# A change to a kernel

A Trainium2 kernel in raw Bass. Each change is traced through the code before it is run; then its result is given, and at the end why.

## The inputs

From the reference program:

~~~python
D_MODEL = 1024
BATCH = 1
SEQ = 256
DEPTH = 2
N_MIXERS = 2
N_MAMBA = (DEPTH + 1) // 2
N_MOBA = DEPTH // 2
SSM_EXPAND = 2
SSM_D_INNER = SSM_EXPAND * D_MODEL
SSM_HEAD_DIM = 64
SSM_HEADS = SSM_D_INNER // SSM_HEAD_DIM
SSM_GROUPS = 8
SSM_HEADS_PER_GROUP = SSM_HEADS // SSM_GROUPS
SSM_STATE = 128
SSM_CONV = 4
SSM_CHUNK = 256
SSM_CONV_DIM = SSM_D_INNER + 2 * SSM_GROUPS * SSM_STATE
SSM_IN_DIM = SSM_D_INNER + SSM_CONV_DIM + SSM_HEADS
ATTN_HEAD_DIM = 64
ATTN_HEADS = D_MODEL // ATTN_HEAD_DIM
MOBA_BLOCK = 256
MOBA_TOPK = 3
MOBA_Q_CHUNK = 16
ALIBI_MAX_BIAS = 8.0
D_FF = 2816
RMS_EPS = 1e-6
N_CONV_LAYERS = (DEPTH + N_MIXERS - 1) // N_MIXERS
N_NSA_LAYERS = DEPTH // N_MIXERS
CONV_WIDTH = 31
N_HEADS = 16
HEAD_DIM = 64
N_KV = 4
GROUP = N_HEADS // N_KV
ROT_DIM = HEAD_DIM // 4
ROPE_THETA = 500000.0
CMP_LEN = 32
CMP_STRIDE = 16
CMP_HIDDEN = 256
SEL_LEN = 64
SEL_TOPK = 16
WINDOW = 512
Q_BLOCK = 128
FFN_CONV_WIDTH = 3
EPS = 1e-6
PROJ_COLS = sum(PROJ_SIZES)
def setup_inputs(seed=0):
    out = dict(first_inputs(seed))
    for name, value in second_inputs(seed + 1).items():
        if name != "x":
            out[name + "_2"] = value
    return out
def setup_inputs(seed=0):
    import zlib
    import numpy as np
    out = dict(_drawn_inputs(seed))
    spreads = {}
    factors = {'ssm_conv_b': 6.036,
     'ssm_d': 4.882,
     'ssm_norm_w': 2.967,
     'conv_b_pw1_2': 3.838,
     'conv_ln_b_2': 4.021,
     'nsa_q_norm_2': 8.0,
     'nsa_kc_norm_2': 8.0,
     'nsa_ks_norm_2': 8.0,
     'nsa_kw_norm_2': 8.0,
     'nsa_pe_k_2': 8.0,
     'ffn_b_dw_2': 4.318}
    for name, (base, spread) in spreads.items():
        noise = np.random.default_rng([zlib.crc32(name.encode()), seed]).standard_normal(out[name].shape)
        drawn = base * np.exp(spread * noise) if base else spread * noise
        out[name] = __import__('jax').numpy.asarray(drawn.astype(out[name].dtype))
    for name, factor in factors.items():
        out[name] = (out[name] * factor).astype(out[name].dtype)
    return out
~~~

## The kernel

This version passes the check below. Parts that the changes do not touch are left out, as marked.

~~~python
from contextlib import ExitStack
import numpy as np
import concourse.bass as bass
from concourse import mybir
F32 = mybir.dt.float32
BF16 = mybir.dt.bfloat16
F32R = mybir.dt.float32r
ALU = mybir.AluOpType
ACT = mybir.ActivationFunctionType
AX_X = mybir.AxisListType.X
P = 128
L = 256
D = 1024
KD = D // P
# ... lines 15 to 17 left out
INNER = 2048
KI = INNER // P
SH = 32
GRP = 8
HPG = SH // GRP
AH = 16
HD = 64
NB = 3
NCMP = 15
EPS = 1e-6
TRI = L + P
SLOT = 2048
RING = 6
MRING = 3
GATE_SLOT = 8
MSLOTS = 12
NMOD = 6
MOD_ORDER = list(range(8)) + list(range(12, 24)) + list(range(8, 12)) + list(range(24, 72))
FOLD_AT = (2, 4, 7)
FSLOTS = 3 * PAIRS
LAYERS = [("ffn0", FSLOTS), ("ssm", 24 + 8), ("ffn1", FSLOTS), ("ffn2", FSLOTS), ("moba", 12 + 4),
          ("ffn3", FSLOTS), ("conf", 8 + 4), ("cffn0", FSLOTS), ("nsa", 10 + 4 + 4), ("cffn1", FSLOTS)]
AT_SLOT = {}
SLOTS = 0
for _name, _n in LAYERS:
    AT_SLOT[_name] = SLOTS
# ... lines 44 to 63 left out
def constants():
# ... lines 65 to 71 left out
    tri = [(s0 + i[:, None] <= t[None, :]).astype(np.float32) for s0 in (0, P)]
    put("tri", np.concatenate([tri[0], tri[1][:, P:]], 1))
    sq = np.concatenate([1 - tri[0], (1 - tri[1])[:, P:]], 1) * np.float32(-1e30)
# ... lines 75 to 101 left out
        self.eng, self.sem, self.n, self.off = eng, sem, 0, 0
    def link(self, ins, behind=0):
        ins.then_inc(self.sem, 1)
        self.n += 1
        self.eng.wait_ge(self.sem, self.n + self.off - behind)
def build(nc, x_in, c_in, vec_in, small_in, con_in, mod_in, w_in, out):
    with ExitStack() as ctx:
        def sb(name, shape, dt=F32):
            return ctx.enter_context(nc.sbuf_tensor(name, shape, dt))
        def sem(name):
            return ctx.enter_context(nc.semaphore(name))
        ring = sb("ring", [P, RING, SLOT])
        mring = sb("mring", [P, MRING, 2, D])
# ... lines 115 to 117 left out
        ones = sb("ones", [P, P])
# ... lines 119 to 122 left out
        H = sb("H", [P, KD, L])
        rstd = sb("rstd", [P, 2 * L])
# ... lines 125 to 130 left out
        ARENA = 24000
        arena_at = nc.sbuf_base
        arena = sb("arena", [P, ARENA])
        def part(at, *shape):
            n = int(np.prod(shape))
            assert at + n <= ARENA
            v = arena[:, at:at + n]
            if len(shape) == 2:
                return v.rearrange("p (a b) -> p a b", a=shape[0])
            if len(shape) == 3:
                return v.rearrange("p (a b c) -> p a b c", a=shape[0], b=shape[1])
            return v
        def rounded(name, at, *shape):
            assert at + int(np.prod(shape)) <= ARENA
            return nc.alloc_sbuf_tensor_at(name, [P, *shape], F32R, offset=arena_at + 4 * at)
        act_buf = part(0, 2, L)
        hid_hi = rounded("hid_hi", 2 * L, 4, L)
        hid_lo = rounded("hid_lo", 6 * L, 4, L)
        H_hi = rounded("H_hi", 10 * L, KD, L)
        H_lo = nc.alloc_sbuf_tensor_at("H_lo", [P, KD, L], F32R, offset=h_at)
        SPLIT_AT = [ARENA - 2 * SLOT * i for i in (1, 2, 3)]
        w_hi = [rounded(f"w_hi{i}", a, SLOT) for i, a in enumerate(SPLIT_AT)]
        w_lo = [rounded(f"w_lo{i}", a + SLOT, SLOT) for i, a in enumerate(SPLIT_AT)]
        Z = part(0, KI, L)
        XBC = part(KI * L, 2 * KI, L)
# ... lines 156 to 176 stand in the diff
        V = part(4096, 2, D)
        O = part(6144, KD, L)
        LAG = 3
        PBUF = LAG + 1
        def pairs_of(at, n):
            return part(at, n, 2, TRI)
        PT = pairs_of(8192, 2)
        nmax = part(8192 + 4 * TRI, PBUF, 2, 2)
        psum_ = part(8192 + 4 * TRI + 4 * PBUF, PBUF, 2, 2)
        HR = nc.alloc_sbuf_tensor_at("HR", [P, KD * L + 2 * L], F32, offset=h_at)
# ... lines 187 to 192 left out
        KS = part(10130, 2, L)
        KW = part(10642, 2, L)
        KC = part(11154, 2, L)
        VC = part(11666, 2, L)
# ... lines 197 to 217 left out
        taps = part(4864, TAPS, L)
        acc = ctx.enter_context(nc.psum_tensor("acc", [P, 4, 512], F32))
        up = ctx.enter_context(nc.psum_tensor("up", [P, 2, 512], F32))
        stat = ctx.enter_context(nc.psum_tensor("stat", [P, 512], F32))
# ... lines 222 to 229 stand in the diff
            return con[:, CON[name] + a:CON[name] + b]
        ident = cs("ident", 0, P)
        vec_landed, con_landed, small_landed, x_landed = (sem(s) for s in (
            "vec_landed", "con_landed", "small_landed", "x_landed"))
        slot_landed = [sem(f"slot_landed{i}") for i in range(RING)]
        mod_landed = [sem(f"mod_landed{i}") for i in range(MRING)]
        late_landed = [sem(f"late_landed{i}") for i in range(MRING)]
        slot_done = sem("slot_done")
        lead_ready = sem("lead_ready")
        sqz_used = sem("sqz_used")
        zhi_ready = sem("zhi_ready")
        o_taken = sem("o_taken")
        ohi_ready = sem("ohi_ready")
        mod_used = sem("mod_used")
# ... lines 244 to 250 left out
        sq_ready = sem("sq_ready")
# ... lines 252 to 256 left out
        h_ready = sem("h_ready")
        pair_free = sem("pair_free")
# ... lines 259 to 268 left out
        misc_ready = sem("misc_ready")
        xt_ready = sem("xt_ready")
        misc_used = sem("misc_used")
        aux_v = sem("aux_v")
# ... lines 273 to 279 stand in the diff
        y_free = sem("y_free")
        score_ready = sem("score_ready")
        mask_done = sem("mask_done")
        max_ready = sem("max_ready")
# ... lines 284 to 324 left out
        def _(sp):
            sp.dma_start(cact[:, :], c_in).then_inc(c_landed, 16)
            sp.dma_start(vec[:, :], vec_in).then_inc(vec_landed, 16)
            def load_mod(n, m, wait):
                if wait is not None:
                    sp.wait_ge(mod_used, wait)
                sp.dma_start(mring[:, n % MRING, :, :], mod_in[m]).then_inc(mod_landed[n % MRING], 16)
# ... lines 332 to 334 left out
            sp.dma_start(con[:, :], con_in).then_inc(con_landed, 16)
            for n in range(MRING, GATE_SLOT):
                load_mod(n, n, n - MRING + 1)
            for j in range(RING):
                sp.dma_start(ring[:, j, :], w_in[j]).then_inc(slot_landed[j], 16)
            sp.dma_start(small[:, :], small_in).then_inc(small_landed, 16)
            with sp.Fori(1, SLOTS // RING) as it:
                for j in range(RING):
                    sp.wait_ge(slot_done, (it - 1) * RING + j + 1)
                    sp.dma_start(ring[:, j, :], w_in[it * RING + j]).then_inc(slot_landed[j], 16)
            sp.wait_ge(x_ready, XR["end"])
            sp.dma_start(out, X[:, :, :]).then_inc(out_stored, 16)
# ... lines 347 to 355 stand in the diff
                    pool.tensor_tensor(O_lo[:, j, :], O[:, j, :], O_hi[:, j, :].bitcast(F32), ALU.subtract).then_inc(h_ready, 1)
                units = list(units)
                per = len(units) // KD
                for u in range(len(units) + 1):
                    if u < len(units):
                        b = u % PBUF
                        pool.wait_ge(norm_ready, base["u"] + u + 1)
                        for tt, (c0, c1) in enumerate(((0, P), (P, TRI))):
                            ins = pool.tensor_tensor(Pb[b][:, :, c0:c1], Pb[b][:, :, c0:c1],
                                                     psum_[:, b, tt, :].unsqueeze(2).to_broadcast([P, 2, c1 - c0]),
                                                     ALU.mult)
                        ins.then_inc(p_ready, 1)
                    t = u - LAG - 3
                    if t >= 0 and (t + 1) % per == 0:
# ... lines 370 to 375 stand in the diff
                for tap in range(1, 31):
                    n = 30 * i + tap - 1
                    pool.wait_ge(tap_ready, 31 * i + tap + 1)
                    pool.tensor_tensor(CV[:, m, :], CV[:, m, :], taps[:, n % (TAPS - 1), :], ALU.add).then_inc(tap_added, 1)
# ... lines 380 to 382 left out
        def _(pe):
            state = dict(h=0, free=0, sq=0, misc=0, split=0, hid=0, rcp=0, presum=0, conv=0)
            mm = pe.matmul
            def landed(n, it=0):
                pe.wait_ge(slot_landed[n % RING], 16 * (n // RING + 1) + it * 16)
                return ring[:, n % RING, :]
            def sum_tiles(src, n, presum=True):
# ... lines 390 to 392 left out
                for m in range(n):
# ... lines 394 to 396 left out
                    if not presum or m:
                        pe.wait_ge(sq_ready, state["sq"])
# ... lines 399 to 482 left out
            def project_out(n0, src):
                for j in range(4):
                    w = landed(n0 + j)
                    for k in range(KD):
# ... lines 487 to 489 left out
                        for e in range(2):
                            ins = mm(acc[:, j, e * L:(e + 1) * L], w[:, k * L + e * P:k * L + (e + 1) * P],
                                     src[:, k, :], start=(k == 0 and e == 0), stop=(k == KD - 1),
                                     skip_group_check=True)
                    ins.then_inc(slot_done, 1)
            def misc_step(ins):
                ins.then_inc(misc_ready, 1)
                state["misc"] += 1
            def misc_wait():
                pe.wait_ge(misc_used, state["misc"])
            def ssm(n0):
                f0, s0 = state["free"], state["split"]
                pe.wait_ge(split_ready, s0 + 1)
                for k in range(KD):
                    state["h"] += 1
                    pe.wait_ge(h_ready, state["h"])
                    for tt in range(2):
                        dst, rows = misc[:, tt * SH:(tt + 1) * SH], slice(tt * P, (tt + 1) * P)
# ... lines 508 to 510 left out
                misc_step(ins)
                def pair_of(n, it=0):
                    pe.wait_ge(split_ready, s0 + n + 2 + it * RING)
                    if n >= 2:
                        pe.wait_ge(pair_free, f0 + n - 1 + it * RING)
                    for k in range(KD):
                        for e in range(2):
                            ins = three(up[:, n % 2, e * L:(e + 1) * L], buffer_of(n0, n % 2),
                                        slice(k * L + e * P, k * L + (e + 1) * P), H_hi_ssm[:, k, :], H_lo[:, k, :],
                                        start=(k == 0 and e == 0), stop=(k == KD - 1))
# ... lines 521 to 597 stand in the diff
                    for k in range(KI):
                        if m == 0:
                            state["h"] += 1
                            pe.wait_ge(h_ready, state["h"])
                        ins = three(acc_t(m), buffer_of(n0, 24 + m), slice(k * P, (k + 1) * P), Z_hi[:, k, :],
                                    Z_lo[:, k, :], start=(k == 0 and m % 2 == 0), stop=(k == KI - 1))
                    ins.then_inc(slot_done, 1)
                    if m == 0:
                        spread_root()
            def value_pairs(n0, count):
                for j in range(count):
                    pe.wait_ge(pair_free, state["free"] - 1)
                    w = landed(n0 + j)
                    for k in range(KD):
                        for tt in range(2):
                            ins = mm(up[:, state["free"] % 2, tt * L:(tt + 1) * L], H[:, k, tt * P:(tt + 1) * P],
                                     w[:, k * L:(k + 1) * L], start=(k == 0 and tt == 0), stop=(k == KD - 1),
                                     skip_group_check=True)
                    ins.then_inc(slot_done, 1)
                    state["free"] += 1
            def pairs(n0, count):
                for j in range(count):
                    if j >= 2:
                        pe.wait_ge(pair_free, state["free"] - 1)
                    pair(n0 + j, up[:, state["free"] % 2, :], H, first=(j == 0))
                    state["free"] += 1
            def attention(units, base, Pb, out=None):
# ... lines 625 to 627 left out
                for u in range(n + LAG + 1):
# ... lines 629 to 649 left out
                    if u >= LAG + 1:
# ... lines 651 to 655 left out
                        dst = [up[rows, a["tile"] % 2, 0:L] for e, rows in both]
# ... lines 657 to 702 left out
            def sum_tiles_plain(src):
                for i, m in enumerate(CONV_ORDER):
# ... lines 705 to 709 left out
                    ins = mm(stat[:, 0:L], ones[:, :], src[:, m, :], start=(i == 0), stop=(i == KD - 1),
                             skip_group_check=True)
# ... lines 712 to 717 left out
            def nsa(n0):
# ... lines 719 to 816 left out
                for tt in range(2):
                    for j in range(KD):
                        ins = mm(acc[:, tt, j * HD:(j + 1) * HD], Q[:, j, tt * P:(tt + 1) * P],
                                 kdiag[:, (j // 4) * HD:(j // 4 + 1) * HD], start=(j == 0), stop=True,
                                 skip_group_check=True)
# ... lines 822 to 857 left out
        def _(act):
            state = dict(x=0, h=0, xn=0, stat=0, free=0, hid=0, silu=0, dwc=0, misc=0, aux_v=0, mod=0)
            order = Chain(act, s_done)
            def root(width):
                state["stat"] += 1
                act.wait_ge(stat_ready, state["stat"])
                act.activation(rtok[:, :], stat[:, 0:2], ACT.Sqrt, scale=1.0 / width,
                               bias=eps[:, 0:1]).then_inc(root_ready, 1)
# ... lines 866 to 902 left out
            def ffn(n0, conv=False):
                high(n0, 2)
                def after(s, it):
# ... lines 906 to 918 left out
                    if f is not None:
                        act.wait_ge(pair_free, state["free"] + f + 1 + it * 4)
                        if f >= 2:
                            act.wait_ge(slot_done, n0 + 3 * (f // 2) - 1 + it * 6)
                        act.activation(hid_hi[:, f % 4, :], a, ACT.Copy).then_inc(hid_hi_ready, 1)
# ... lines 924 to 937 left out
            def ssm(n0):
                v, e, lnu, u = (soft[:, i].rearrange("p a h -> p (a h)") for i in range(4))
                f0, silu0 = state["free"], state["silu"]
                def lead(s):
                    act.wait_ge(slot_done, n0 + s + 1)
                    for t in range(2):
                        c = 2 * s + t
                        ins = act.activation(XBC[:, c, :], up[:, s % 2, t * L:(t + 1) * L], ACT.Identity,
                                             scale=v1("conv_w", 96 + c), bias=v1("conv_b", c))
                    ins.then_inc(lead_ready, 1)
                def silu(s):
                    act.wait_ge(pair_free, f0 + s + 1)
                    act.activation(XBC[:, 2 * s:2 * s + 2, :], XBC[:, 2 * s:2 * s + 2, :], ACT.Silu).then_inc(silu_ready, 1)
                aux_wait()
                act.activation(e, e, ACT.Exp).then_inc(aux_s, 1)
# ... lines 953 to 959 stand in the diff
                    else:
                        if s == 16:
                            silu(15)
                        act.wait_ge(slot_done, n0 + s + 1)
                        act.activation(Z[:, 2 * (s - 16):2 * (s - 16) + 2, :], up[:, s % 2, :].rearrange("p (a t) -> p a t", a=2),
                                       ACT.Silu).then_inc(pair_free, 1)
                    if s < 23:
# ... lines 967 to 988 stand in the diff
                for s in range(27, 32):
                    high(n0, s)
            def attention(units, base, Pb, out=None):
                n = len(list(units))
                per = n // KD
                def high_out(j):
                    act.wait_ge(o_taken, base["o"] + j + 1)
                    act.activation(O_hi[:, j, :], O[:, j, :], ACT.Copy).then_inc(ohi_ready, 1)
                for u in range(n + LAG):
                    if u >= LAG:
# ... lines 999 to 1002 left out
                        act.activation(PT[:, t % 2, :, :], acc[:, 2:4, 0:TRI], ACT.Copy).then_inc(pt_ready, 1)
                    if u < n:
                        act.wait_ge(max_ready, base["u"] + u + 1)
                        b = u % PBUF
                        for e in range(2):
                            for tt, (c0, c1) in enumerate(((0, P), (P, TRI))):
                                ins = act.activation(Pb[b][:, e, c0:c1], Pb[b][:, e, c0:c1], ACT.Exp,
                                                     bias=nmax[:, b, tt, e:e + 1], accum_out=psum_[:, b, tt, e:e + 1])
# ... lines 1011 to 1018 left out
            def evacuate(n, dst, scale=1.0):
                act.wait_ge(slot_done, n + 1)
# ... lines 1021 to 1023 left out
            def moba(n0):
                dst = [(Q[:, 2 * j:2 * j + 2, :], HD ** -0.5) for j in range(4)]
# ... lines 1026 to 1034 left out
            def conformer(n0):
                free0 = state["free"]
                todo = [(i, tap) for i in range(len(CONV_POOL)) for tap in range(31)]
                def products(count):
                    for i, tap in todo[:count]:
                        m, n = CONV_POOL[i], 30 * i + tap - 1
                        if tap == 0:
                            act.wait_ge(pair_free, free0 + m + 1)
                            act.activation(CV[:, m, :], UP[:, m, 0:L], ACT.Identity, scale=v1("w_dw", m),
                                           bias=v1("b_dw", m)).then_inc(tap_ready, 1)
# ... lines 1045 to 1050 left out
                for m in range(KD):
# ... lines 1052 to 1054 left out
                    act.activation(sgb[:, m % 2, :], up[:, state["free"] % 2, L:2 * L], ACT.Sigmoid,
                                   bias=v1("b_pw1", KD + m)).then_inc(silu_ready, 1)
# ... lines 1057 to 1066 left out
                for m in range(KD):
                    state["xn"] += 1
                    act.wait_ge(xn_ready, state["xn"])
                    act.activation(CV[:, m, :], CV[:, m, :], ACT.Silu, scale=v1("ln_g", m),
                                   bias=v1("ln_b", m)).then_inc(h_ready, 1)
                    state["h"] += 1
            def head_root(n):
                state["misc"] += 1
                act.wait_ge(misc_ready, state["misc"])
                act.activation(rstd[:, 0:n], misc[:, 0:n], ACT.Sqrt, scale=1.0 / HD,
                               bias=eps[:, 0:1]).then_inc(root_ready, 1)
            def nsa(n0):
# ... lines 1079 to 1082 left out
                dst = [Q[:, 2 * j:2 * j + 2, :] for j in range(4)] + [KS, KW, KC, VC]
                for j in range(8):
# ... lines 1085 to 1088 left out
                    if j == 6:
                        state["stat"] += 1
                        act.wait_ge(stat_ready, state["stat"])
                        act.activation(inv12, stat[:, 0:48], ACT.Sqrt, scale=1.0 / HD,
                                       bias=eps[:, 0:1]).then_inc(root_ready, 1)
# ... lines 1094 to 1154 left out
        def _(dve):
# ... lines 1156 to 1278 left out
            def ffn(n0, i=None, then=None, mod=None):
                low(n0, 2)
                links = 0 if i is None else 8
                def after(s, it):
                    f = hidden_tile(s)
                    if f is not None:
                        o, a = act_buf[:, f % 2, :], up[:, f % 2, 0:L]
                        if i is not None:
# ... lines 1287 to 1297 left out
                            dve.scalar_tensor_tensor(out=o[:, 2:L], in0=a[:, 0:L - 2], scalar=w[0], in1=o[:, 2:L],
                                                     op0=ALU.mult, op1=ALU.add).then_inc(dwc_ready, 1)
                        dve.wait_ge(silu_ready, state["silu"] + f + 1 + it * 4)
                        dve.tensor_tensor(o, o, up[:, f % 2, L:2 * L], ALU.mult).then_inc(pair_free, 1)
                    if s + 3 + 6 * (it if isinstance(it, int) else 0) < FSLOTS:
                        low(n0, s + 3, it)
                    if f is not None:
                        dve.wait_ge(hid_hi_ready, state["hid"] + f + 1 + it * 4)
                        dve.tensor_tensor(hid_lo[:, f % 4, :], o, hid_hi[:, f % 4, :].bitcast(F32),
                                          ALU.subtract).then_inc(hid_ready, 1)
# ... lines 1308 to 1327 left out
                update_ffn(n0, "gate" if i is None else "plain", then, square=i != 1)
            def misc_wait():
                state["misc"] += 1
                dve.wait_ge(misc_ready, state["misc"])
# ... lines 1332 to 1338 stand in the diff
                                       heads(v1("dt_bias", 0, SH)), ALU.add))
                dve.scalar_tensor_tensor(out=e, in0=v, scalar=-1.0, in1=v, op0=ALU.mult,
                                         op1=ALU.min).then_inc(aux_v, 1)
                dve.wait_ge(aux_s, 3)
                link(dve.tensor_scalar(u, e, 1.0, -1.0, ALU.add, ALU.add))
                link(dve.tensor_tensor(lnu, lnu, e, ALU.mult))
                link(dve.scalar_tensor_tensor(out=e, in0=u, scalar=0.0, in1=e, op0=ALU.is_equal, op1=ALU.mult))
                link(dve.tensor_scalar(u, u, 1e-30, None, ALU.max))
# ... lines 1347 to 1357 stand in the diff
                        for tap in range(1, 4):
                            for t in range(2):
                                c = 2 * s + t
                                o = XBC[:, c, tap:L]
                                ins = dve.scalar_tensor_tensor(out=o, in0=up[:, s % 2, t * L:(t + 1) * L - tap],
                                                               scalar=v1("conv_w", (3 - tap) * 32 + c), in1=o,
                                                               op0=ALU.mult, op1=ALU.add)
                                if tap == 3 and t == 1:
                                    ins.then_inc(pair_free, 1)
                                else:
                                    link(ins, behind=1)
                    else:
# ... lines 1370 to 1427 stand in the diff
                inverse_root()
                row = rstd[:, 0:L]
                link(dve.tensor_copy(row, stat[:, L:2 * L]))
                for m in range(KD):
                    if m % 2 == 0:
# ... lines 1433 to 1438 left out
                        dve.wait_ge(slot_done, n0 + 24 + m + 2)
# ... lines 1440 to 1507 left out
                    dve.scalar_tensor_tensor(out=UP[:, m, 30:30 + L], in0=up[:, state["free"] % 2, 0:L],
                                             scalar=v1("b_pw1", m), in1=sgb[:, m % 2, :], op0=ALU.add,
                                             op1=ALU.mult).then_inc(pair_free, 1)
# ... lines 1511 to 1716 left out
def kernel(x, c, norm_g, mod_w, mod_b, ffn_w_gate, ffn_w_up, ffn_w_down, ssm_w_in, ssm_conv_w, ssm_conv_b,
# ... lines 1718 to 1724 left out
    A = np.asarray
# ... lines 1726 to 1749 left out
    at = np.cumsum([0, 1024] + [256] * 6 + [48])
# ... lines 1751 to 1770 left out
    heads = [(j // 4 * 2 + half) * 4 + j % 4 for j in range(KD) for half in (0, 1)]
# ... lines 1772 to 1775 left out
        "ssm": wide(w_in[:, :, INNER:INNER + 4096]) + wide(w_in[:, :, :INNER]) + wide(ktiles(ssm_w_out[0]), P),
# ... lines 1777 to 1786 left out
    weights = np.stack([s for name, _ in LAYERS for s in stream[name]])
# ... lines 1788 to 1799 left out
~~~

## The check

Each version is built for the chip and then run in the instruction-level simulator with its race detector on. The run must end, and the outputs must be finite and agree with the reference within bounds. A version can fail by a data race, a semaphore race, a deadlock, NaN or inf, wrong values, a read of memory that it has not written, or a refusal by the build. The simulator fills memory that was never written with NaN and refuses most reads of bytes that still belong to an earlier tile.

## Change 1, to the kernel above

~~~diff
--- before.py
+++ after.py
@@ -156,21 +156,28 @@
         Z_lo = rounded("Z_lo", 0, KI, L)
         Z_hi = rounded("Z_hi", KI * L, KI, L)
         at = 3 * KI * L
-        tri_r = rounded("tri_r", at, TRI)
-        dta_hi = rounded("dta_hi", at + TRI, 2, SH)
-        dta_lo = rounded("dta_lo", at + TRI + 2 * SH, 2, SH)
-        dtT = part(at + TRI + 4 * SH, 4, SH)
-        acT = part(at + TRI + 8 * SH, 2, SH)
-        soft = part(at + TRI + 10 * SH, 4, 2, SH)
-        negA = part(at + TRI + 18 * SH, SH)
-        at += TRI + 19 * SH
+        cum_r = rounded("cum_r", at, TRI)
+        sel_r = rounded("sel_r", at + TRI, SH)
+        id_bf = nc.alloc_sbuf_tensor_at("id_bf", [P, P], BF16, offset=arena_at + 4 * (at + TRI + SH))
+        mask_bf = nc.alloc_sbuf_tensor_at("mask_bf", [P, P], BF16, offset=arena_at + 4 * (at + TRI + 3 * SH))
+        at += TRI + 5 * SH
+        dtT = part(at, 2, SH)
+        dta = part(at + 2 * SH, 2, 4 * SH)
+        nacT = part(at + 10 * SH, 2, SH)
+        soft = part(at + 12 * SH, 4, 2, SH)
+        negA = part(at + 20 * SH, SH)
+        at += 21 * SH
         H_hi_ssm = rounded("H_hi_ssm", at, KD, L)
         XT = part(at, 2, INNER)
         assert at + KD * L <= SPLIT_AT[1]
         dtw_hi = rounded("dtw_hi", 11200, KD, SH)
         dtw_lo = rounded("dtw_lo", 11456, KD, SH)
-        Wd = H.rearrange("p k t -> p (k t)")[:, 0:4 * TRI].rearrange("p (b t) -> p b t", b=4)
-        Yt = H.rearrange("p k t -> p (k t)")[:, 4 * TRI:4 * TRI + 2 * L].rearrange("p (b t) -> p b t", b=2)
+        WBUF = 3
+        Wd = part(at + 2 * INNER, WBUF, 2, TRI)
+        assert at + 2 * INNER + WBUF * 2 * TRI <= SPLIT_AT[0]
+        YBUF = 4
+        Yt = H[:, 0:YBUF, :]
+        sqz = H[:, YBUF:KD, :]
         Q = part(0, KD, L)
         K = part(2048, KD, L)
         QR = part(2048, KD, L)
@@ -222,8 +229,6 @@
         misc = ctx.enter_context(nc.psum_tensor("misc", [P, 512], F32))
         def acc_t(m):
             return acc[:, m // 2, (m % 2) * L:(m % 2 + 1) * L]
-        def sqz(m):
-            return rstd[:, (m % 2) * L:(m % 2 + 1) * L]
         def v1(name, col=0, n=1):
             return vec[:, VEC[name] + col:VEC[name] + col + n]
         def cs(name, a, b):
@@ -273,7 +278,11 @@
         aux_s = sem("aux_s")
         bc_ready = sem("bc_ready")
         cb_ready = sem("cb_ready")
-        seg_ready = sem("seg_ready")
+        sel_ready = sem("sel_ready")
+        cum_ready = sem("cum_ready")
+        xt_used = sem("xt_used")
+        zg_ready = sem("zg_ready")
+        sqz_ready = sem("sqz_ready")
         exp_ready = sem("exp_ready")
         w_ready = sem("w_ready")
         y_done = sem("y_done")
@@ -347,9 +356,10 @@
             sp.wait_ge(out_stored, 16)
         @block.gpsimd
         def _(pool):
-            for n in range(GATE_SLOT, NMOD * MSLOTS):
-                pool.wait_ge(mod_used, n - MRING + 1)
-                pool.dma_start(mring[:, n % MRING, :, :], mod_in[MOD_ORDER[n]]).then_inc(late_landed[n % MRING], 16)
+            def load_mods(n0, n1):
+                for n in range(n0, n1):
+                    pool.wait_ge(mod_used, n - MRING + 1)
+                    pool.dma_start(mring[:, n % MRING, :, :], mod_in[MOD_ORDER[n]]).then_inc(late_landed[n % MRING], 16)
             def attention(units, base, Pb, out=None):
                 def low(j):
                     pool.wait_ge(ohi_ready, base["o"] + j + 1)
@@ -370,6 +380,23 @@
                         low(t // per)
                 for j in range((len(units) - LAG - 2) // per, KD):
                     low(j)
+            def ssm(n0):
+                load_mods(GATE_SLOT, 2 * MSLOTS + MRING)
+                pool.wait_ge(con_landed, 16)
+                pool.wait_ge(slot_done, n0)
+                pool.tensor_tensor(sel_r[:, :], ident[:, 0:SH], ident[:, SH:2 * SH], ALU.add)
+                pool.tensor_copy(id_bf[:, :], ident)
+                pool.tensor_copy(mask_bf[:, :], cs("mask_sq", 0, P)).then_inc(sel_ready, 1)
+                load_mods(2 * MSLOTS + MRING, 2 * MSLOTS + 8 + MRING)
+                for m in range(KI):
+                    pool.wait_ge(y_free, m + 1)
+                    pool.tensor_tensor(Z[:, m, :], Z[:, m, :], Yt[:, m % YBUF, :], ALU.mult).then_inc(zg_ready, 1)
+                    pool.wait_ge(zg_ready, m + 1)
+                    if m >= KD - YBUF:
+                        pool.wait_ge(sqz_used, m - (KD - YBUF) + 1)
+                    pool.tensor_tensor(sqz[:, m % (KD - YBUF), :], Z[:, m, :], Z[:, m, :], ALU.mult).then_inc(sqz_ready, 1)
+            ssm(AT_SLOT["ssm"])
+            load_mods(2 * MSLOTS + 8 + MRING, NMOD * MSLOTS)
             attention(pairs_moba(), UNITS["moba"], Pb_moba)
             for i, m in enumerate(CONV_POOL):
                 pool.wait_ge(tap_ready, 31 * i + 1)
@@ -521,77 +548,81 @@
                     ins.then_inc(slot_done, 1)
                 for n in range(RING):
                     pair_of(n)
+                misc_wait()
+                tri0, tri1 = cs("tri", 0, L), cs("tri", L, TRI)
+                mm(misc[:, 0:SH], tri0[:, 0:P], dta[:, 0, 0:SH], start=True, stop=True, skip_group_check=True)
+                mm(misc[:, SH:2 * SH], tri0[:, P:L], dta[:, 0, 0:SH], start=True, stop=False, skip_group_check=True)
+                mm(misc[:, SH:2 * SH], tri1, dta[:, 1, 0:SH], start=False, stop=True, skip_group_check=True)
+                c0 = 2 * SH
+                mm(misc[:, c0:c0 + L], dta[:, 0, :], tri0, start=True, stop=False, skip_group_check=True)
+                mm(misc[:, c0 + P:c0 + L], dta[:, 1, :], tri1, start=False, stop=True, skip_group_check=True)
+                mm(misc[:, c0 + L:c0 + TRI], dta[:, 0, :], tri0[:, P:L], start=True, stop=False, skip_group_check=True)
+                misc_step(mm(misc[:, c0 + L:c0 + TRI], dta[:, 1, :], tri1, start=False, stop=True, skip_group_check=True))
                 with pe.Fori(0, 3) as it:
                     for n in range(RING, 2 * RING):
                         pair_of(n, it)
                 state["free"] += 24
                 state["split"] += 25
-                misc_wait()
-                tri0, tri1 = cs("tri", 0, L), cs("tri", L, TRI)
-                mm(misc[:, 0:SH], tri0[:, 0:P], dtT[:, 2, :], start=True, stop=True, skip_group_check=True)
-                mm(misc[:, SH:2 * SH], tri0[:, P:L], dtT[:, 2, :], start=True, stop=False, skip_group_check=True)
-                misc_step(mm(misc[:, SH:2 * SH], tri1, dtT[:, 3, :], start=False, stop=True,
-                             skip_group_check=True))
+                pe.wait_ge(sel_ready, 1)
+                pe.wait_ge(cum_ready, 1)
                 pe.wait_ge(pair_free, state["free"])
-                for j in range(8):
-                    if j >= 2:
-                        pe.wait_ge(pair_free, state["free"] - 1)
+                def transpose_x(n):
+                    if n >= 1:
+                        pe.wait_ge(xt_used, n)
                     for tt in range(2):
                         for e in range(2):
-                            ins = pe.transpose(up[:, j % 2, (2 * tt + e) * P:(2 * tt + e + 1) * P],
-                                               XBC[:, 2 * j + e, tt * P:(tt + 1) * P], ident)
+                            ins = pe.transpose(misc[:, (2 * tt + e) * P:(2 * tt + e + 1) * P],
+                                               XBC[:, 2 * n + e, tt * P:(tt + 1) * P], ident)
                     ins.then_inc(xt_ready, 1)
-                    state["free"] += 1
-                pe.wait_ge(pair_free, state["free"])
-                pe.wait_ge(aux_s, 4)
-                def y(h):
-                    pe.wait_ge(w_ready, h + 1)
-                    if h % 2 == 0 and h >= 4:
-                        pe.wait_ge(y_free, h // 2 - 1)
-                    dst = up[(h % 2) * HD:(h % 2 + 1) * HD, (h // 2) % 2, 0:L]
-                    mm(dst, XT[:, 0, h * HD:(h + 1) * HD], Wd[:, h % 4, 0:L], start=True, stop=False,
-                       skip_group_check=True)
-                    mm(dst[:, P:L], XT[:, 1, h * HD:(h + 1) * HD], Wd[:, h % 4, L:TRI], start=False, stop=True,
-                       skip_group_check=True).then_inc(y_done, 1)
-                for h in range(SH):
-                    g = h // HPG
-                    if h % HPG == 0:
-                        if g >= 2:
-                            pe.wait_ge(w_ready, HPG * (g - 1))
-                        Bg, Cg = XBC[:, KI + g, :], XBC[:, KI + GRP + g, :]
-                        mm(acc[:, 2 + g % 2, 0:L], Bg[:, 0:P], Cg, start=True, stop=True, skip_group_check=True)
-                        mm(acc[:, 2 + g % 2, L:TRI], Bg[:, P:L], Cg[:, P:L], start=False, stop=True,
-                           skip_group_check=True).then_inc(cb_ready, 1)
-                    if h >= 2:
-                        pe.wait_ge(seg_ready, h - 1)
-                    bc = acc[:, h % 2, :]
-                    mm(bc[:, 0:L], dta_hi[:, 0, h:h + 1].to_broadcast([P, P]), tri_r[:, 0:L], start=True, stop=False,
-                       skip_group_check=True)
-                    mm(bc[:, 0:L], dta_lo[:, 0, h:h + 1].to_broadcast([P, P]), tri_r[:, 0:L], start=False, stop=False,
-                       skip_group_check=True)
-                    mm(bc[:, P:L], dta_hi[:, 1, h:h + 1].to_broadcast([P, P]), tri_r[:, L:TRI], start=False,
-                       stop=False, skip_group_check=True)
-                    mm(bc[:, P:L], dta_lo[:, 1, h:h + 1].to_broadcast([P, P]), tri_r[:, L:TRI], start=False,
-                       stop=True, skip_group_check=True).then_inc(bc_ready, 1)
-                    if h >= 2:
-                        y(h - 2)
-                    if h >= 11 and h % 2:
-                        m = (h - 11) // 2
-                        state["sq"] += 1
-                        pe.wait_ge(sq_ready, state["sq"])
-                        for tt in range(2):
-                            ins = mm(stat[:, tt:tt + 1], sqz(m)[:, tt * P:(tt + 1) * P], ones[:, 0:1],
-                                     start=(m == 0 and tt == 0), stop=False, skip_group_check=True)
-                        ins.then_inc(sqz_used, 1)
-                y(SH - 2)
-                y(SH - 1)
-                for m in range((SH - 11 + 1) // 2, KI):
-                    state["sq"] += 1
-                    pe.wait_ge(sq_ready, state["sq"])
+                def y(j):
+                    pe.wait_ge(w_ready, j + 1)
+                    if j >= 2:
+                        pe.wait_ge(y_free, j - 1)
+                    dst = [up[e * HD:(e + 1) * HD, j % 2, 0:L] for e in range(2)]
+                    for e in range(2):
+                        h = 2 * j + e
+                        mm(dst[e], XT[:, 0, h * HD:(h + 1) * HD], Wd[:, j % WBUF, e, 0:L], start=True, stop=False,
+                           skip_group_check=True)
+                    for e in range(2):
+                        h = 2 * j + e
+                        ins = mm(dst[e][:, P:L], XT[:, 1, h * HD:(h + 1) * HD], Wd[:, j % WBUF, e, L:TRI], start=False,
+                                 stop=True, skip_group_check=True)
+                    ins.then_inc(y_done, 1)
+                SUM_LAG = 5
+                def square_sums(m):
+                    pe.wait_ge(sqz_ready, m + 1)
                     for tt in range(2):
-                        ins = mm(stat[:, tt:tt + 1], sqz(m)[:, tt * P:(tt + 1) * P], ones[:, 0:1], start=False,
-                                 stop=(m == KI - 1), skip_group_check=True)
+                        ins = mm(stat[:, tt:tt + 1], sqz[:, m % (KD - YBUF), tt * P:(tt + 1) * P], ones[:, 0:1],
+                                 start=(m == 0 and tt == 0), stop=(m == KI - 1), skip_group_check=True)
                     ins.then_inc(sqz_used if m < KI - 1 else stat_ready, 1)
+                for j in range(KI + 2):
+                    if j < KI:
+                        g = j // 2
+                        if j % 2 == 0:
+                            if g >= 2:
+                                pe.wait_ge(w_ready, 2 * (g - 1))
+                            Bg, Cg = XBC[:, KI + g, :], XBC[:, KI + GRP + g, :]
+                            mm(acc[:, 2 + g % 2, 0:L], Bg[:, 0:P], Cg, start=True, stop=True, skip_group_check=True)
+                            mm(acc[:, 2 + g % 2, L:TRI], Bg[:, P:L], Cg[:, P:L], start=False, stop=True,
+                               skip_group_check=True).then_inc(cb_ready, 1)
+                        for h in (2 * j, 2 * j + 1):
+                            if h >= 2:
+                                pe.wait_ge(exp_ready, h - 1)
+                            bc = acc[:, h % 2, 0:TRI]
+                            mm(bc, sel_r[:, h:h + 1].to_broadcast([P, P]), cum_r[:, :], start=True, stop=False,
+                               skip_group_check=True)
+                            for c in (0, L):
+                                ins = mm(bc[:, c:c + P], id_bf[:, :], mask_bf[:, :], start=False, stop=True,
+                                         skip_group_check=True)
+                            ins.then_inc(bc_ready, 1)
+                        if j % 2 == 0:
+                            transpose_x(j // 2)
+                    if j >= 2:
+                        y(j - 2)
+                    if j >= SUM_LAG:
+                        square_sums(j - SUM_LAG)
+                for m in range(KI + 2 - SUM_LAG, KI):
+                    square_sums(m)
                 for m in range(KD):
                     state["split"] += 1
                     pe.wait_ge(split_ready, state["split"])
@@ -953,7 +984,6 @@
                 act.activation(negA, v1("a_log", 0, SH), ACT.Exp).then_inc(aux_s, 1)
                 act.wait_ge(aux_s, 2)
                 act.activation(lnu, e, ACT.Ln, bias=ones[:, 0:1]).then_inc(aux_s, 1)
-                act.activation(tri_r[:, :], cs("tri", 0, TRI), ACT.Copy).then_inc(aux_s, 1)
                 for s in range(24):
                     if s < 16:
                         lead(s)
@@ -967,22 +997,29 @@
                         high(n0, s + 2)
                     if 1 <= s <= 15:
                         silu(s - 1)
-                state["free"] += 24 + 8
+                    if s == RING:
+                        act.wait_ge(misc_ready, 2)
+                        act.activation(cum_r[:, :], misc[:, 2 * SH:2 * SH + TRI], ACT.Copy).then_inc(aux_s, 1)
+                state["free"] += 24
                 state["silu"] += 16
-                def square(m):
-                    act.wait_ge(y_free, 0 + m + 1)
-                    if m >= 2:
-                        act.wait_ge(sqz_used, m - 1)
-                    act.activation(sqz(m), Z[:, m, :], ACT.Square).then_inc(sq_ready, 1)
+                def high_z(m):
+                    act.wait_ge(zg_ready, m + 1)
                     act.activation(Z_hi[:, m, :], Z[:, m, :], ACT.Copy, scale=v1("ssm_norm", m)).then_inc(zhi_ready, 1)
-                for h in range(SH):
-                    act.wait_ge(seg_ready, h + 1)
-                    act.activation(Wd[:, h % 4, :], Wd[:, h % 4, :], ACT.Exp).then_inc(exp_ready, 1)
-                    if h >= 6 and h % 2 == 0:
-                        square((h - 6) // 2)
-                for m in range(SH // 2 - 3, SH // 2):
-                    square(m)
-                act.wait_ge(y_done, SH)
+                act.wait_ge(cum_ready, 1)
+                for j in range(KI):
+                    if j >= WBUF:
+                        act.wait_ge(y_done, j - WBUF + 1)
+                    for e in range(2):
+                        h = 2 * j + e
+                        act.wait_ge(bc_ready, h + 1)
+                        act.activation(Wd[:, j % WBUF, e, 0:L], acc[:, h % 2, 0:L], ACT.Exp, bias=nacT[:, 0, h:h + 1])
+                        act.activation(Wd[:, j % WBUF, e, L:TRI], acc[:, h % 2, L:TRI], ACT.Exp,
+                                       bias=nacT[:, 1, h:h + 1]).then_inc(exp_ready, 1)
+                    if j >= 4:
+                        high_z(j - 4)
+                for m in range(KI - 4, KI):
+                    high_z(m)
+                act.wait_ge(y_done, KI)
                 high(n0, 25)
                 high(n0, 26)
                 root(INNER)
@@ -1332,7 +1369,7 @@
             def ssm(n0):
                 misc_wait()
                 v, e, lnu, u = (soft[:, i] for i in range(4))
-                dt, dta = dtT[:, 0:2, :], dtT[:, 2:4, :]
+                dt = dtT[:, :, :]
                 def heads(a):
                     return a.unsqueeze(1).to_broadcast([P, 2, SH])
                 link(dve.tensor_tensor(v, misc[:, 0:2 * SH].rearrange("p (a h) -> p a h", a=2),
@@ -1347,11 +1384,11 @@
                 link(dve.reciprocal(u, u))
                 link(dve.tensor_tensor(lnu, lnu, u, ALU.mult))
                 link(dve.tensor_tensor(lnu, lnu, e, ALU.add))
+                dt4 = dt.unsqueeze(2).to_broadcast([P, 2, 4, SH])
+                negA4 = negA.unsqueeze(1).unsqueeze(1).to_broadcast([P, 2, 4, SH])
                 link(dve.scalar_tensor_tensor(out=dt, in0=v, scalar=0.0, in1=lnu, op0=ALU.max, op1=ALU.add))
                 link(dve.tensor_scalar(negA, negA, -1.0, None, ALU.mult))
-                link(dve.tensor_tensor(dta, dt, heads(negA), ALU.mult))
-                link(dve.tensor_copy(dta_hi[:, :, :], dta))
-                dve.tensor_tensor(dta_lo[:, :, :], dta, dta_hi[:, :, :].bitcast(F32), ALU.subtract).then_inc(misc_used, 1)
+                dve.tensor_tensor(dta.rearrange("p a (r h) -> p a r h", r=4), dt4, negA4, ALU.mult).then_inc(misc_used, 1)
                 for s in range(24):
                     if s < 16:
                         dve.wait_ge(lead_ready, s + 1)
@@ -1370,58 +1407,50 @@
                         fold(2, s - 16)
                     if s + 2 <= 24:
                         low(n0, s + 2)
+                    if s == RING:
+                        misc_wait()
+                        dve.wait_ge(aux_s, 4)
+                        dve.tensor_scalar(nacT.rearrange("p a h -> p (a h)"), misc[:, 0:2 * SH], -1.0, None, ALU.mult)
+                        dve.tensor_tensor(cum_r[SH:2 * SH, :], misc[SH:2 * SH, 2 * SH:2 * SH + TRI],
+                                          cum_r[SH:2 * SH, :].bitcast(F32), ALU.subtract).then_inc(cum_ready, 1)
                 state["free"] += 24
                 state["silu"] += 16
-                misc_wait()
-                dve.tensor_copy(acT.rearrange("p a h -> p (a h)"), misc[:, 0:2 * SH]).then_inc(misc_used, 1)
-                dve.wait_ge(misc_used, 2)
-                dve.wait_ge(aux_s, 4)
                 state["aux_s"] += 1
-                for j in range(8):
-                    dve.wait_ge(xt_ready, j + 1)
+                def weights(j):
+                    dve.wait_ge(exp_ready, 2 * j + 2)
+                    if j % 2 == 0:
+                        dve.wait_ge(cb_ready, j // 2 + 1)
+                    cb = acc[:, 2 + (j // 2) % 2, 0:TRI].unsqueeze(1).to_broadcast([P, 2, TRI])
+                    dve.tensor_tensor(Wd[:, j % WBUF, :, :], Wd[:, j % WBUF, :, :], cb, ALU.mult).then_inc(w_ready, 1)
+                def scale_x(n):
+                    dve.wait_ge(xt_ready, n + 1)
                     dve.tensor_tensor(
-                        XT[:, :, j * L:(j + 1) * L].rearrange("p a (h c) -> p a h c", c=HD),
-                        up[:, j % 2, :].rearrange("p (a h c) -> p a h c", a=2, c=HD),
-                        dtT[:, 0:2, 4 * j:4 * j + 4].unsqueeze(3).to_broadcast([P, 2, 4, HD]),
-                        ALU.mult).then_inc(pair_free, 1)
-                state["free"] += 8
-                def weight(h):
-                    dve.wait_ge(exp_ready, h + 1)
-                    if h % HPG == 0:
-                        dve.wait_ge(cb_ready, h // HPG + 1)
-                    dve.tensor_tensor(Wd[:, h % 4, :], Wd[:, h % 4, :], acc[:, 2 + (h // HPG) % 2, 0:TRI],
-                                      ALU.mult).then_inc(w_ready, 1)
-                def gated(m):
-                    dve.wait_ge(y_done, 2 * m + 2)
-                    link(dve.scalar_tensor_tensor(out=Yt[:, m % 2, :], in0=XBC[:, m, :], scalar=v1("ssm_d", m),
-                                                  in1=up[:, m % 2, 0:L], op0=ALU.mult, op1=ALU.add))
-                    dve.tensor_tensor(Z[:, m, :], Z[:, m, :], Yt[:, m % 2, :], ALU.mult).then_inc(y_free, 1)
+                        XT[:, :, n * L:(n + 1) * L].rearrange("p a (h c) -> p a h c", c=HD),
+                        misc[:, :].rearrange("p (a h c) -> p a h c", a=2, c=HD),
+                        dtT[:, 0:2, 4 * n:4 * n + 4].unsqueeze(3).to_broadcast([P, 2, 4, HD]),
+                        ALU.mult).then_inc(xt_used, 1)
+                def skip(m):
+                    dve.wait_ge(y_done, m + 1)
+                    if m >= YBUF:
+                        dve.wait_ge(zg_ready, m - YBUF + 1)
+                    dve.scalar_tensor_tensor(out=Yt[:, m % YBUF, :], in0=XBC[:, m, :], scalar=v1("ssm_d", m),
+                                             in1=up[:, m % 2, 0:L], op0=ALU.mult, op1=ALU.add).then_inc(y_free, 1)
                 def low_z(m):
                     dve.wait_ge(zhi_ready, m + 1)
                     dve.scalar_tensor_tensor(out=Z_lo[:, m, :], in0=Z[:, m, :], scalar=v1("ssm_norm", m),
                                              in1=Z_hi[:, m, :].bitcast(F32), op0=ALU.mult,
                                              op1=ALU.subtract).then_inc(h_ready, 1)
-                for h in range(SH):
-                    dve.wait_ge(bc_ready, h + 1)
-                    if h >= 4:
-                        dve.wait_ge(y_done, h - 3)
-                    dve.scalar_tensor_tensor(out=Wd[:, h % 4, 0:L], in0=acc[:, h % 2, 0:L], scalar=acT[:, 0, h:h + 1],
-                                             in1=cs("mask_sq", 0, L), op0=ALU.subtract, op1=ALU.add)
-                    dve.scalar_tensor_tensor(out=Wd[:, h % 4, L:TRI], in0=acc[:, h % 2, P:L],
-                                             scalar=acT[:, 1, h:h + 1], in1=cs("mask_sq", L, TRI), op0=ALU.subtract,
-                                             op1=ALU.add).then_inc(seg_ready, 1)
-                    if h >= 1:
-                        weight(h - 1)
-                    if h >= 5 and h % 2:
-                        gated((h - 5) // 2)
-                    if h >= 9 and h % 2:
-                        low_z((h - 9) // 2)
-                weight(SH - 1)
-                for m in (KI - 2, KI - 1):
-                    gated(m)
-                    low_z(m - 2)
-                low_z(KI - 2)
-                low_z(KI - 1)
+                for j in range(KI + 2):
+                    if j < KI:
+                        if j % 2 == 0:
+                            scale_x(j // 2)
+                        weights(j)
+                    if j >= 2:
+                        skip(j - 2)
+                    if j >= 5:
+                        low_z(j - 5)
+                for m in range(KI - 3, KI):
+                    low_z(m)
                 state["sq"] += KI
                 low(n0, 25)
                 low(n0, 26)
~~~

### Trace

1. The hunks in order.
 - Arena: `tri_r`, `dta_hi/lo` and `acT` go. `cum_r`, `sel_r`, `id_bf`, `mask_bf`, a fourfold `dta` and `nacT` arrive. `Wd` moves to the arena with 3 buffers; `Yt` and `sqz` share `H`.
 - Semaphores: `seg_ready` goes; `sel_ready`, `cum_ready`, `xt_used`, `zg_ready`, `sqz_ready` arrive.
 - Pool: mod loads are split. A new `ssm` builds constants, gates Z and squares it.
 - PE: the cumulative sums come after pair 5. Transposes go through `misc`, scores through `sel_r`, `cum_r` and a bf16 mask, and y runs by head pairs.
 - ACT: copies `cum_r` at `s == RING`, applies Exp with bias `nacT`, runs `high_z`; it no longer squares.
 - DVE: writes `nacT` and the low rows of `cum_r`, then `weights`, `scale_x`, `skip`, `low_z`.

2. Space, in floats. `at` starts at 12288. `cum_r` ends at 12672, `sel_r` at 12704, `id_bf` (256 bytes, 64 floats) at 12768, `mask_bf` at 12832. `dtT` ends at 12896, `dta` at 13152, `nacT` at 13216, `soft` at 13472, `negA` at 13504. `H_hi_ssm` ends at 15552, under `SPLIT_AT[1]` = 15808. `XT` ends at 17600 and `Wd` adds 2304, ending at 19904, which equals `SPLIT_AT[0]`. The asserts hold with nothing to spare.

3. Do `XT` and `Wd` overwrite split buffer 1 (15808 to 19904) while it is in use? Pair 23 is its last early reader. `scale_x(0)` waits `xt_ready`, raised by PE after that pair, and ACT's Exp waits `bc_ready`, later still. Slot 25 is split only after `act.wait_ge(y_done, KI)`, and on DVE after `skip(15)`, which waits y_done 16. Ordered.

4. The sums in `misc`. Columns 0:64 hold the per-token sums and 64:448 the transposed ones, inside 512. Each `start=True` clears the bank's bits but not its data, as the Trainium skill's PSUM page states. Each accumulating matmul directly follows the start that set its columns: SH:2SH, then c0+P:c0+L, then c0+L:c0+TRI. The values stand. `dta` is ready, since `misc_wait()` needs misc_used 1, which the `dta` write raises.

5. Is the score value right? `sel_r` column h is 1 at rows h and h+32. `cum_r` row h is the rounded sum and row h+32 the remainder, because `dta` repeats heads four times. The product is high plus low. The bf16 identity adds the -1e30 mask to columns 0:128 and 256:384, the two diagonal blocks. `bias=nacT` subtracts the token's own sum, using index 0 for 0:L and 1 for L:TRI. The formula agrees.

6. Same-bank reads of `misc`: DVE waits `aux_s` 4, raised by ACT's copy, before reading. PE's first transpose waits `cum_ready` 1, after DVE's last read. Later transposes wait `xt_used`. The simultaneous-bank suspicion ends there.

7. Do pairs 0 to 6 deadlock? PE issues the sums after pair 5. ACT and DVE need misc_ready 2 only at the end of s = 6, after pair 6, which PE issues after those sums. Pool's `sel_ready` needs `slot_done` n0, met when the previous layer finishes, and mods up to n = 26. Folds at s = 16 to 23 use mods 24 to 31; the second load call supplies 27 on. No cycle appears in the printed lines; the earlier users of mods are left out.

8. Pool's loop, m = 0: waits y_free 1, writes `Z[:, 0, :]` with `zg_ready`, waits `zg_ready` 1, then reads `Z[:, 0, :]` into `sqz[:, 0, :]` with `sqz_ready`. At m = 4 it waits sqz_used 1. `Yt` reuse: `skip(4)` waits zg_ready 1, so buffer 0 has been read. `Wd` reuse: j = 3 waits y_done 1. Both are closed.

9. Who else touches Z after the gate? `Z_lo = rounded("Z_lo", 0, KI, L)` and `Z = part(0, KI, L)` share bytes: `Z_lo[:, m, :]` is `Z[:, m, :]`. `low_z(m)` waits only `dve.wait_ge(zhi_ready, m + 1)` and then overwrites these bytes. `high_z(m)` waits `act.wait_ge(zg_ready, m + 1)`, raised by the gating multiply before the square. So ACT's copy and Pool's square both start from zg_ready m+1, and DVE's write follows the copy alone.

10. Does another wait order the square first? The square of m is known complete through `sqz_ready` m+1, or through a zg_ready of m+2 by Pool order. Take m = 0: `low_z(0)` runs at DVE j = 5. Before it come `weights(5)`, needing exp_ready 12, and `skip(3)`, needing y_done 4 and no zg wait since 3 < YBUF. The scores of j = 5 on PE precede `square_sums(0)`, and y(3) in that PE trip also precedes it. ACT at j = 4 has done only `high_z(0)`. Nothing reaches sqz_ready 1.

11. A middle trip, m = 7, DVE j = 12: `skip(10)` waits zg_ready 7, `zhi_ready` 8 gives zg_ready 8; ordering needs 9. PE has passed `square_sums(6)`, so sqz_ready 7, one short. The last, m = 15: zhi_ready 16 gives zg_ready 16, and no gate 16 exists. ACT's copy of 256 elements by the ScalarE formula in the Trainium skill takes about 400 ns; Pool's two-input work runs near 2.6 cycles per element, about 555 ns plus dispatch. DVE's write can land while Pool is still reading Z[15]. The former code squared on ACT ahead of the `zhi_ready` copy on the same queue; that protection was removed. This is an unordered write against a read.

12. Remaining counts. `misc_used` now rises once in ssm against two `misc_step` calls, so a later PE `misc_wait()` would be one short; its callers in nsa are left out. DVE keeps `state["sq"] += KI` although ACT no longer raises `sq_ready`; its later use is also left out. Either could hang, but only after the ssm loop.

13. Weighing: the low-part write on DVE against Pool's square of the same Z tile has no semaphore path on any schedule, and it lies inside ssm. The stale counts come later and rest on unseen lines. The forecast is that the race detector reports the Z and `Z_lo` conflict first, with a later hang as the second possibility.

Verdict before the run: it fails with a data race (chance of passing: 5 in 100).

### Result

The version failed with a data race.

~~~text
RaceCondition: Single-core race (core 0)
WRITE(Z_lo_59) without proper synchronization with prior op READ(arena) which is Pool instruction #37, but this WRITE is only synchronized with Pool instructions through #36.
Prior Instruction I-237 :  PL TensorTensor wait:S[zg_ready]>=1 out=[dt.float32@H_set+1024:[[2048, 128], [1, 256]]] in=[dt.float32@arena_set:[[24000, 128], [1, 256]], dt.float32@arena_set:[[24000, 128], [1, 256]]] op=AluOpType.mult  update:S[sqz_ready]++1
Current Instruction I-10167 : DVE TensorScalarPtr wait:S[zhi_ready]>=1 out=[dt.float32r@Z_lo_59_set:[[4096, 128], [1, 256]]] in=[dt.float32@arena_set:[[24000, 128], [1, 256]], dt.float32@vec_set+432:[[996, 128], [1, 1]], dt.float32@Z_hi_60_set:[[4096, 128], [1, 256]]] op0=AluOpType.mult reverse0=False op1=AluOpType.subtract reverse1=False apply_transpose=False is_tensor_scalar_addr=False is_scalar_tensor_tensor=True is_tensor_tensor_scan=False negate_second_output=False  update:S[h_ready]++1
~~~

## Trying a fix

Step 9 found it: Pool #37, I-237, reads Z[:, 0, :]; DVE's I-10167, synchronized only through #36, writes Z_lo over it. `low_z` must wait `sqz_ready`. Step 12's two counts are mended too; their later use is likely, since its lines are left out.

~~~diff
--- before.py
+++ after.py
@@ -1411,5 +1411,6 @@
                         misc_wait()
                         dve.wait_ge(aux_s, 4)
-                        dve.tensor_scalar(nacT.rearrange("p a h -> p (a h)"), misc[:, 0:2 * SH], -1.0, None, ALU.mult)
+                        dve.tensor_scalar(nacT.rearrange("p a h -> p (a h)"), misc[:, 0:2 * SH], -1.0, None,
+                                          ALU.mult).then_inc(misc_used, 1)
                         dve.tensor_tensor(cum_r[SH:2 * SH, :], misc[SH:2 * SH, 2 * SH:2 * SH + TRI],
                                           cum_r[SH:2 * SH, :].bitcast(F32), ALU.subtract).then_inc(cum_ready, 1)
@@ -1438,4 +1439,5 @@
                 def low_z(m):
                     dve.wait_ge(zhi_ready, m + 1)
+                    dve.wait_ge(sqz_ready, m + 1)
                     dve.scalar_tensor_tensor(out=Z_lo[:, m, :], in0=Z[:, m, :], scalar=v1("ssm_norm", m),
                                              in1=Z_hi[:, m, :].bitcast(F32), op0=ALU.mult,
@@ -1452,5 +1454,4 @@
                 for m in range(KI - 3, KI):
                     low_z(m)
-                state["sq"] += KI
                 low(n0, 25)
                 low(n0, 26)
~~~

The new wait orders each square before its low part. It closes no cycle: square m needs `square_sums(m - 4)`, in PE trip m + 1, and `low_z(m)` follows `weights(m + 5)` or the last weights. `misc_used` again rises twice for two steps, and DVE's `sq` count drops the 16 increments ACT no longer makes. The remaining risk is a left-out use of `sq`, or another fault behind the first. Chance of passing: 80 in 100.

The patched version passed the check.

The run passed in the simulator, not run on a chip. The new wait cures the race; the same wait in `high_z` would also serve. The `misc_used` and `state["sq"]` hunks restore the agreement between raised and expected counts, but were not tested alone, and their need rests on left-out lines.

## Why change 1 failed

A wait covers only what precedes the increments it counts. `zg_ready` is raised by Pool's gate, so the copy chained to it proves nothing of the square behind that gate. In the earlier kernel ACT issued `ACT.Square` before the Copy that raised `zhi_ready`, and ScalarE's queue is strict FIFO.

On a chip (not run) nothing orders the pair; a late square would sum low parts and spoil the norm. But the skill's SBUF page says a DVE operation with two SBUF inputs and a Pool operation reading SBUF exclude each other, and the square normally starts first, so harm is unclear.

The trace in hindsight. Steps 9 and 10 decided it. Step 2's "The asserts hold with nothing to spare" is false for the first assert: 15552 against 15808 leaves 256 floats; only the `Wd` assert is exact. Step 3's "later still" is false too: at j = 0 PE issues the scores, which raise `bc_ready`, before `transpose_x(0)`, which raises `xt_ready`; both follow pair 23, so its conclusion stands. Step 11's "DVE's write can land while Pool is still reading" leaves out the SBUF page's port exclusion: the square holding the port would block `low_z`, so danger needs DVE to start first. Its 400 ns for ACT's copy fits an immediate scale; `high_z` passes a `[P, 1]` scale, about 93 ns more, which is still shorter than Pool's 555 ns.

Step 7's fold indices and step 12's later hangs rest on left-out lines. The failing run did reach `low_z(0)`, which follows the folds of s = 16 to 23 on DVE, so no deadlock held it there; the race stopped it before step 12's hangs were tested. The patched version mends both counts together with the race, so its pass does not show whether either stale count would have hung.

To carry over. When a read moves to another engine while a later in-place write keeps its old wait, check whether that wait's chain, or that of another wait ahead of the write, starts after the moved read or only after the operation in front of it.
